# A change to a kernel

A Trainium2 kernel in raw Bass. Each change is traced through the code before it is run; then its result is given, and at the end why.

## The inputs

From the reference program:

~~~python
D_MODEL = 1024
BATCH = 1
SEQ = 128
DEPTH = 2
DEC_BATCH = 1
DEC_SEQ = 512
PAST_LEN = 128
GRID_W = 64
EPS = 1e-6
ROPE_THETA = 10000.0
QBLOCK = 128
NEG_INF = -1e30
NA_HEADS = 6
NA_DH = 64
NA_WIN_R = 8
NA_WIN_C = 16
NA_QB = NA_WIN_C
NA_KB = 2 * NA_WIN_C
NA_WIDTH = NA_HEADS * NA_DH
POOL_WINDOWS = (2, 4, 8, 16)
POOL_G = 64
POOL_WIDTH = POOL_G * len(POOL_WINDOWS)
MLA_HEADS = 6
MLA_NOPE = 64
MLA_ROPE = 32
MLA_QK = MLA_NOPE + MLA_ROPE
MLA_V = 64
MLA_Q_RANK = 256
MLA_KV_RANK = 128
MLA_WIDTH = MLA_HEADS * MLA_V
MIX_WIDTH = NA_WIDTH + POOL_WIDTH + MLA_WIDTH
IN_SPLITS = (NA_WIDTH, NA_WIDTH, NA_WIDTH, POOL_WIDTH, MLA_Q_RANK, MLA_KV_RANK, MLA_ROPE)
IN_WIDTH = sum(IN_SPLITS)
PEER_HEADS = 8
PEER_NKEYS = 128
PEER_NEXP = PEER_NKEYS * PEER_NKEYS
PEER_DKEY = 128
PEER_TOPK = 16
PEER_TOK_BLOCK = 128
kernel_name = 'hybrid_flow_backbone_step'
~~~

The reference program's inputs, by name, type and shape:

~~~text
x_prompt: float32 [1, 128, 1024]
x_sample: float32 [1, 512, 1024]
c: float32 [1, 1024]
cache_nat_k: float32 [1, 2, 128, 6, 64]
cache_nat_v: float32 [1, 2, 128, 6, 64]
cache_mla_ckv: float32 [1, 2, 128, 128]
cache_mla_krope: float32 [1, 2, 128, 32]
c_ctx: float32 [1024]
w_mod: float32 [2, 1024, 6144]
b_mod: float32 [2, 6144]
norm1: float32 [2, 1024]
norm2: float32 [2, 1024]
w_in: float32 [2, 1024, 1824]
na_q_norm: float32 [2, 64]
na_k_norm: float32 [2, 64]
na_rel_bias: float32 [2, 6, 15, 31]
pool_w: float32 [2, 4, 64, 64]
pool_scale: float32 [2, 256]
mla_cq_norm: float32 [2, 256]
mla_ckv_norm: float32 [2, 128]
mla_w_uq: float32 [2, 256, 6, 96]
mla_w_ukv: float32 [2, 128, 6, 128]
mla_q_norm: float32 [2, 96]
mla_k_norm: float32 [2, 96]
w_out: float32 [2, 1024, 1024]
peer_wq: float32 [2, 1024, 1024]
peer_subkeys: float32 [2, 2, 128, 64]
peer_u: float32 [2, 16384, 1024]
peer_v: float32 [2, 16384, 1024]
~~~

## The kernel

This version passes the check below. Parts that the changes do not touch are left out, as marked.

~~~python
import itertools
import numpy as np
import concourse.bass as bass
from concourse import mybir
from contextlib import ExitStack
P = 128
D = 1024
KC = D // P
LAYERS = 2
NB = 5
CTX = NB
NKB = NB + 1
GRID_W, ROWS, STRIP = 64, 8, 16
EPS = 1e-6
HEADS = 6
DH = 64
WIDTH = HEADS * DH
# ... lines 18 to 20 left out
POOL_W = POOL_G * len(POOLS)
QK, ROPE, KVR, QR = 96, 32, 128, 256
PH, NKEYS, TOPK = 8, 128, 16
# ... lines 24 to 31 left out
CHUNK = {f"m{i}": ("mod", 512 * i, 512) for i in range(12)}
CHUNK.update(A=("in", 0, WIDTH), B=("in", WIDTH, WIDTH), C=("in", 2 * WIDTH, WIDTH),
             D=("in", 3 * WIDTH, POOL_W + QR), E=("in", 3 * WIDTH + POOL_W + QR, KVR + ROPE),
# ... lines 35 to 40 stand in the diff
UNITS = LAYERS * NB * PH
BLOCK_ROWS = PH * TOPK
ALL_ROWS = UNITS * TOPK
U_RING, V_RING, DIAGS = 4, 4, 7
# ... lines 45 to 52 left out
def key_blocks(kind, b):
    if b == 0:
        return [0]
    if kind == "mla":
# ... lines 57 to 71 left out
class Steps:
    def __init__(self, sem, steps):
        self.sem, self.no = sem, {step: i + 1 for i, step in enumerate(steps)}
    def at(self, step):
        return self.no[step]
    def done(self, step):
        return self.sem, self.no[step]
class Slots:
    def __init__(self, full, turns):
        self.full, self.n = full, len(full)
        self.turns, self.no = turns, {key: i for i, key in enumerate(turns)}
    def slot(self, key):
        return self.no[key] % self.n
    def before(self, key):
        i = self.no[key]
# ... lines 87 to 89 left out
    def filled(self, key):
        return self.fills(key), self.no[key] // self.n + 1
# ... lines 92 to 94 left out
        self.at, self.turn, self.prior = {}, {}, {}
# ... lines 96 to 104 left out
        self.at[key], self.turn[key] = best, self.count[lead]
        self.prior[key] = [p for p in dict.fromkeys(self.latest[i] for i in best) if p is not None]
# ... lines 107 to 116 left out
    def filled(self, key):
        return self.full[self.lead(key)], self.turn[key]
# ... lines 119 to 121 left out
    kind = step[0]
# ... lines 123 to 136 left out
    kind = step[0]
# ... lines 138 to 145 left out
def modulation(l, first, last):
    out = []
    for m in range(first, last):
        out += [("mrow", l, m)]
        out += [("mcol", l, m)] * (m not in (4, 5, 10, 11))
    return out
def norm1(l, blocks):
    out = []
    for i in range(len(blocks) + 1):
        out += [("nx", "n1", l, b) for b in blocks[i:i + 1]]
        out += [("nT", "n1", l, b) for b in blocks[i - 1:i] if i]
    return out
def heads_of_prompt(l):
    b = 0
    return [("pr", "A", l, b), ("pr", "B", l, b), ("sc", "A", l, b), ("pr", "C", l, b), ("tu", "A", l, b),
            ("sc", "B", l, b), ("pr", "D", l, b), ("tu", "B", l, b), ("sc", "D", l, b), ("pr", "E", l, b),
            ("cq", l, b), ("sc", "E", l, b), ("up", l, b), ("ck", l, b), ("us", l, b), ("kp", l, b), ("uT", l, b),
            ("kv", l, b), ("pd", l, 0, 0), ("py", l, 0, b), ("ks", l, b), ("pd", l, 0, 1), ("py", l, 1, b),
            ("kT", l, b)]
# ... lines 165 to 196 left out
def attention(l, items):
    out = []
    for i in range(len(items) + 2):
        if i < len(items):
            out += [("s", l, *items[i])]
        if 1 <= i <= len(items):
            out += [("pt", l, *items[i - 1])]
        if i >= 2:
            out += [("pv", l, *items[i - 2])]
    return out
def items_of(kind, blocks):
    return [(kind, b, h) for b in blocks for h in range(HEADS)]
# ... lines 209 to 223 left out
def blend(main, other):
    out, j = [], 0
    for i, step in enumerate(main):
        out += [step]
        while j < len(other) and (j + 1) * len(main) <= (i + 1) * len(other):
            out += [other[j]]
            j += 1
    return out + other[j:]
def row_steps(first, end):
    out = []
    for r in range(first, end):
# ... lines 235 to 239 left out
def weave(first, end, mixer):
    total = sum(cost(s) for s in mixer)
    out, i, done, n = [], 0, 0.0, end - first
    for step in row_steps(first, end):
# ... lines 244 to 246 left out
        share = total * (step[1] - first + 1) / n
# ... lines 248 to 252 left out
def prompt_attention(l):
    return attention(l, items_of("mla", GROUP[0]) + items_of("na", GROUP[0]))
def first_sample_block(l):
    return ([("lb", l)] + pooling_of(l, 1) + [("lX", l, 1)]
            + attention(l, items_of("mla", TAILS[1]) + items_of("na", TAILS[1])) + tail(l, 1))
def sample_middle(l):
    return (attention(l, items_of("mla", TAILS[2] + TAILS[3])) + [("lX", l, b) for b in TAILS[2] + TAILS[3]]
            + attention(l, items_of("na", TAILS[2])) + tail(l, 2))
def sample_back(l):
    return attention(l, items_of("na", TAILS[3])) + tail(l, 3)
def first_units(queries):
    return (queries[:1] + [("top", 0)] + queries[1:5] + [("ge", 0)] + queries[5:7] + [("top", 1)] + queries[7:]
            + [("score", 2)])
# ... lines 266 to 274 stand in the diff
    plan += weave(218, 340, sample_back(0))
    plan += [("lv", 1), ("vec", 1), ("lg", 1), ("lc", 1), ("lgb", 1, 0)]
    plan += weave(340, 408, modulation(1, 0, 10))
    plan += weave(408, 592, norm1(1, (0, 1, 2)) + heads_of(1, (0, 1, 2)) + pooling_of(1, 0) + prompt_attention(1)
                  + tail(1, 0) + [("lcv", 1)])
    plan += row_steps(592, 640 + 24) + [("lgb", 1, 1)]
    plan += weave(664, 640 + 94, modulation(1, 10, 12) + norm1(1, (3, 4)) + heads_of(1, (3, 4))
                  + first_sample_block(1))
    plan += weave(734, 858, sample_middle(1))
    plan += weave(858, 980, sample_back(1))
    plan += row_steps(980, ALL_ROWS + V_LAG + 2)
    return plan
def fills_of(step):
    kind = step[0]
    if kind == "vec":
        return [(("vec", step[1]), 1, step), (("subk", step[1]), 1, step)]
# ... lines 291 to 312 left out
    if kind in ("uT", "kT"):
# ... lines 314 to 322 left out
    if kind == "pv" and step[4] == 0:
# ... lines 324 to 343 left out
def build(nc, x_prompt, x_sample, c, c_ctx, cache_nat_k, cache_nat_v, cache_mla_ckv, cache_mla_krope,
# ... lines 345 to 349 left out
    with ExitStack() as ctx:
# ... lines 351 to 357 left out
        def family(name, n):
            return [sem(f"{name}{i}") for i in range(n)]
        XP = sb("x_prompt_block", D)
        HO = sb("h_or_mixed", NB * D)
        NA = sb("na_qkv", 5376)
        ML = sb("mla_qkv_or_x_and_queries", 8832)
        RI = sb("expert_rows", (U_RING + V_RING) * D)
        PQ = sb("first_queries", PH * P)
        WR = sb("weight_ring", SLOTS * KC * 512)
        SC = sb("scratch", 3776)
        GB = sb("bias_or_small_weights", 2304)
# ... lines 369 to 384 left out
        sct = sb("silu_cond", 2 * KC)
        AB = sb("mod_cols", 4 * 16)
# ... lines 387 to 392 left out
        nmax = sb("neg_max", 2)
# ... lines 394 to 403 left out
        def xb(b):
            if b < 2:
                return HO[:, 0:D] if b else XP[:, :]
            at = (0, 3840, 4864)[b - 2]
            return ML[:, at:at + D]
# ... lines 409 to 411 left out
        def pq_of(b):
            lo = (1024, 5888, 6912)[max(b - 2, 0)]
            at = PQ[:, :] if b < 2 else ML[:, lo:lo + D]
            return at.rearrange("p (h t) -> p h t", h=PH)
        def hT(b, k):
# ... lines 417 to 424 stand in the diff
        QM_AT = (3456, 0, 768, 7296, 8064)
        KM_AT = (4224, 2304, 3072, 3840, 4608, 5376)
        VM_AT = (4992, 1536, 1920, 6528, 6912, 6144)
# ... lines 428 to 439 left out
        u_ring = [RI[:, i * D:(i + 1) * D] for i in range(U_RING)]
        v_ring = [RI[:, (U_RING + i) * D:(U_RING + i + 1) * D] for i in range(V_RING)]
# ... lines 442 to 448 left out
        turned = SC[:, 3328:3520].rearrange("p (h e) -> p h e", h=HEADS)
        lat_T = SC[:, 3520:3776].rearrange("p (k t) -> p k t", k=2)
        d_T = [SC[0:POOL_G, 1024:1024 + 2 * n].rearrange("p (g t) -> p g t", g=2) for n in (P, 4 * P)]
# ... lines 452 to 457 stand in the diff
        for name, n in (("cand", 256), ("left2", 256), ("sv", 32), ("si", 32), ("sif", 32), ("tv", 16), ("tj", 16),
                        ("ab", 32), ("abf", 32), ("pick", 32), ("ex", 16), ("flat", 16), ("nmx", 1), ("sum", 1),
                        ("inv", 1)):
# ... lines 461 to 467 left out
        bias = GB[:, :].rearrange("p (h r j) -> p h r j", h=HEADS, r=ROWS)
# ... lines 469 to 473 left out
        plan = whole_order()
        when = {step: i for i, step in enumerate(plan)}
        assert len(when) == len(plan)
        def of_kind(*kinds):
            return [s for s in plan if s[0] in kinds]
        banks = Banks(family("bank_full", 4), family("bank_free", 4))
        for i, step in enumerate(plan):
# ... lines 481 to 490 left out
        for step in plan:
# ... lines 492 to 502 left out
        stats = Slots(family("sums_ready", 4), stat_turns)
        qn_at, qn_prior, in_slot, side = {}, {}, [None] * 3, 0
        for key in qn_turns:
            if key[0] in ("uq", "ukv"):
                side = 1 - side
            i = {"A": 0, "B": 1, "D": 0, "E": 0}.get(key[0], 1 + side)
            qn_at[key], qn_prior[key], in_slot[i] = i, in_slot[i], key
        items = of_kind("s")
        item_no = {s[1:]: i for i, s in enumerate(items)}
# ... lines 512 to 515 left out
        def prior(turns, key, n=1):
            i = turns.index(key)
# ... lines 518 to 524 left out
        def flipped(key):
            k, l, b = key
            return {"A": ("At", l, b), "B": ("Bt", l, b), "D": ("cqt", l, b), "E": ("ckt", l, b),
# ... lines 528 to 533 left out
        def last_part(item):
            return ("pt", *item, len(turn_parts(*item[1:3])) - 1)
        def turned_by_dve(item, part):
            return item[1] == "mla" and item[2] > 0 and part == 0
        chunks, chunk_end = [], {}
        for step in plan:
            ch = chunk_of(step)
            if ch and ch not in chunk_end:
                chunks += [ch]
# ... lines 543 to 549 stand in the diff
            sem(n) for n in ("x_prompt_in", "x_sample_in", "vectors_in", "subkeys_in", "gains_in", "const_in"))
        x_in, x1_in = sem("x_to_norm_in"), sem("x_sample_first_in")
# ... lines 552 to 558 stand in the diff
        ROWS_CLEARED, IDENT_CLEARED, IDENTITY, SKT_CLEARED, IOTA_I, SET_UP = 2, 3, 5, 7, 8, 9
        work_cleared, picker = sem("work_cleared"), sem("picker_step")
        silu_done, vec_cols = sem("silu_done"), sem("vec_cols")
# ... lines 562 to 567 left out
        gained = Steps(sem("gain_applied"), [k for s in plan for k in (
# ... lines 569 to 575 left out
        rope_keys = Steps(sem("rope_keys_copied"), [s[2:] for s in of_kind("pr") if s[1] == "E"])
        values_ready = Steps(sem("mla_values_ready"), [s[1:] for s in of_kind("kp")])
        assembled = Steps(sem("keys_assembled"), [s[1:] for s in of_kind("kv")])
        biased_items = [s[1:] for s in items if s[2] == "na" and s[3] > 0]
# ... lines 580 to 583 left out
        attended = Steps(sem("head_attended"), [s[1:] for s in of_kind("pv") if s[4] < HEADS - 1])
        x_updated = Steps(sem("x_updated"), of_kind("o", "fin"))
        sum_gated = sem("peer_sum_gated")
        u_in, v_in = family("u_row_in", U_RING), family("v_row_in", V_RING)
# ... lines 588 to 593 left out
        top_ready, gexp_ready = sem("top_ready"), sem("gate_exp_ready")
        topk_step, steps_allowed = sem("topk_step"), sem("steps_allowed")
        def position(key):
# ... lines 597 to 603 stand in the diff
            if step[0] == "pr":
                return banks.filled(step[1:])
            return banks.filled(step)
# ... lines 607 to 613 left out
        def head_done(item):
            if item[3] == HEADS - 1:
                return banks.filled(("pv", *item[:3]))
            return attended.done(item)
# ... lines 618 to 621 left out
        v_place = {r: (i, no) for i, turns in enumerate(v_turns) for no, r in enumerate(turns)}
        def v_buffer(row):
            i = v_place[row][0]
            return v_ring[i] if i < V_RING else u_ring[i - V_RING]
# ... lines 626 to 628 left out
        def v_landed(row):
            i, no = v_place[row]
            earlier = 0 if i < V_RING else ALL_ROWS // U_RING
            return v_fills(row), 16 * (earlier + no + 1)
# ... lines 633 to 635 left out
        def all_v_done(row):
            last_pe = max(r for r in pe_rows if r <= row)
            theirs = [r for r in added.no if r <= row]
            return [summed.done(last_pe)] + ([added.done(theirs[-1])] if theirs else [])
        block = ctx.enter_context(nc.Block())
        @block.sync
        def _(sp):
            def weights(no):
# ... lines 644 to 660 stand in the diff
                for a, n, src in ((V_BMOD, 48, b_mod[l]), (V_N1, KC, norm1[l]), (V_N2, KC, norm2[l]),
                                  (V_CQ, 2, mla_cq_norm[l]), (V_CTX, KC, c_ctx), (V_C, KC, c)):
                    sp.dma_start(rows[l][a:a + n, :], src.rearrange("(j p) -> j p", p=P)).then_inc(vectors_in, 16)
                for a, src in ((V_NQ, na_q_norm[l]), (V_NK, na_k_norm[l])):
                    sp.dma_start(rows[l][a:a + 1, :].rearrange("o (h e) -> o h e", h=2),
                                 src.partition_broadcast(2).unsqueeze(0)).then_inc(vectors_in, 16)
# ... lines 667 to 670 left out
            def load_prompt():
                sp.dma_start(XP[:, :], x_prompt).then_inc(xp_in, 16)
            def load_gains(l):
                if l:
                    sp.wait_ge(mask_added.sem, mask_added.at([k for k in biased_items if k[0] == l - 1][-1]))
                    sp.wait_ge(*banks.filled(("pv", l - 1, "na", NB - 1)))
                for a, n, src in ((G_NQ, DH, na_q_norm), (G_NK, DH, na_k_norm), (G_MQ, QK, mla_q_norm),
                                  (G_MK, QK, mla_k_norm), (G_CKV, KVR, mla_ckv_norm), (G_POOL, POOL_W, pool_scale)):
                    sp.dma_start(gains[:, a:a + n], src[l].partition_broadcast(P)).then_inc(gains_in, 16)
# ... lines 680 to 684 left out
            def load_gate_bias(l, which):
                if l:
                    sp.wait_ge(*x_updated.done(("fin", NB - 1) if which else ("o", 0, NB - 1, 1)))
                at = (3 * which + 2) * D
                sp.dma_start(gate_rows[:, which * D:(which + 1) * D],
                             b_mod[l, at:at + D].partition_broadcast(P)).then_inc(gate_bias_in[which], 16)
# ... lines 691 to 693 left out
            def load_cached(l):
                if l:
                    sp.wait_ge(*banks.filled(("pv", l - 1, "na", NB - 1)))
                sp.dma_start(ckc[:, :], cache_nat_k[l]).then_inc(cached_in, 16)
# ... lines 698 to 704 stand in the diff
                    sp.dma_start(HO[:, b * D:(b + 1) * D], x_sample[(b - 1) * P:b * P, :]).then_inc(x_in, 16)
            def load_x(l, b):
                if b == 1:
# ... lines 708 to 712 left out
                if b == 2:
                    sp.wait_ge(*banks.filled(("pv", l, "mla", NB - 1)))
# ... lines 715 to 717 left out
            def load_bias(l):
                sp.wait_ge(*banks.filled(("ukv", l, CTX)))
                sp.wait_ge(*roped.done(("ukv", l, NB - 1)))
                for h in range(HEADS):
                    for r in range(ROWS):
                        src = bass.AP(tensor=rel_bias.tensor,
                                      offset=RB_PAD + (l * HEADS + h) * RB + (WIN_R - 1 - r) * (2 * WIN_C - 1) - STRIP,
                                      ap=[[2 * WIN_C - 1, ROWS], [1, STRIP], [1, SPAN]])
                        sp.dma_start(bias[:, h, r, :], src).then_inc(bias_in, 16)
            def store_keys(ch, l, b):
# ... lines 728 to 730 left out
                if ch == "E" and b == 0:
                    sp.wait_ge(*gained.done(("E", l, 0)))
                    sp.dma_start(new_ckv[l], qn(("E", l, 0))[:, 0:KVR]).then_inc(latent_out, 16)
# ... lines 734 to 739 left out
            def store_block(n):
# ... lines 741 to 743 left out
                sp.wait_ge(*x_updated.done(("fin", n)))
                if l == 0:
                    sp.dma_start(x_mid[(b - 1) * P:b * P, :], HO[:, b * D:(b + 1) * D]).then_inc(x_stored[b - 1], 16)
# ... lines 747 to 753 stand in the diff
                if step[0] in does:
                    does[step[0]](*step[1:])
                if step in next_chunk:
                    weights(next_chunk[step])
# ... lines 758 to 764 left out
        def _(pool):
# ... lines 766 to 782 left out
            def rstd(key, n, mul, add):
# ... lines 784 to 788 left out
                pool.wait_ge(stat_biased, rstd_ready.at(key))
# ... lines 790 to 793 left out
            def project(ch, l, b):
                if ch != "C":
                    n, mul, add = {"A": (HEADS, 1.0, DH * EPS), "B": (HEADS, 1.0 / DH, EPS),
                                   "D": (1, 1.0 / QR, EPS), "E": (1, 1.0 / KVR, EPS)}[ch]
# ... lines 798 to 802 left out
            def rope(key):
                if not 1 <= key[2] < NB:
                    return
                b, done = key[2], roped.at(key)
# ... lines 807 to 809 left out
                for s in range(2):
                    src = v.rearrange("p h (a s i) -> p h a s i", a=2, s=2)[:, :, :, 1 - s, :]
# ... lines 812 to 838 left out
            def expert_row(r):
# ... lines 840 to 843 left out
                if 0 <= v < ALL_ROWS:
                    i, no = v_place[v]
                    if no:
                        pool.wait_ge(*v_done(v_turns[i][no - 1]))
# ... lines 848 to 852 left out
            does = {"nx": norm, "pr": project, "up": queries_up, "kv": keys_up, "us": rope_queries,
# ... lines 854 to 858 left out
        def _(sc):
            a_ = nc.scalar
            def vectors(l):
                if l == 0:
                    sc.wait_ge(vec_cols, 1)
                    a_.activation(sct[:, :], cols[:, V_CTX:V_END], ACT.Silu).then_inc(silu_done, 1)
# ... lines 865 to 867 left out
            def norm(k, l, b):
                key = (k, l, b)
                stat_free(key)
                if k == "n2":
# ... lines 872 to 876 left out
                    src, junk = xb(b), xn2
                elif b == 0:
# ... lines 879 to 883 left out
                    src, junk = xb(0), HO[:, 0:D]
                else:
# ... lines 886 to 896 left out
                    src, junk = HO[:, b * D:(b + 1) * D], xn1(l, b)
                a_.activation(junk, src, ACT.Square, accum_out=stat_cols(stat, key, 1)).then_inc(stats.fills(key), 1)
            def mod_row_evac(l, m):
# ... lines 900 to 903 left out
                a_.activation(mod_row, bank(key), ACT.Copy).then_inc(banks.frees(key), 1)
            def norm_evac(k, l, b):
# ... lines 906 to 911 left out
                for j in range(4):
                    kk = 4 + j
                    ga, sh = a0 + 2 * kk + cnd, a0 + 16 + 2 * kk + cnd
                    ins = a_.activation(hT(b, kk), bank(key)[:, j * P:(j + 1) * P], ACT.Identity,
                                        bias=AB[:, sh:sh + 1], scale=AB[:, ga:ga + 1])
# ... lines 917 to 920 left out
            def project(ch, l, b):
                key = (ch, l, b)
                if ch == "C":
                    sc.wait_ge(*banks.filled(key))
                    a_.activation(v_na(b), bank(key)[:, 0:WIDTH], ACT.Copy).then_inc(banks.frees(key), 1)
                    return
                squares_free(key)
                if ch in "AB":
                    sc.wait_ge(*banks.filled(key))
                    a_.activation(sq[:, 0:WIDTH], bank(key)[:, 0:WIDTH], ACT.Square).then_inc(squares.sem, 1)
# ... lines 931 to 933 left out
                lo, n = (POOL_W, QR) if ch == "D" else (0, KVR)
                a_.activation(sq[:, 0:n], bank(key)[:, lo:lo + n], ACT.Square,
                              accum_out=stat_cols(stat, key, 1)).then_inc(stats.fills(key), 1)
            def turn(ch, l, b):
# ... lines 938 to 967 left out
            def heads_evac(name, l, b, tile):
                for part, (h0, h1) in enumerate(((0, 4), (4, 6))):
                    key = (name, l, b, part)
                    sc.wait_ge(*banks.filled(key))
                    a_.activation(tile[:, h0:h1, :],
# ... lines 973 to 980 left out
            def latent_keys(l, b):
# ... lines 982 to 984 left out
                a_.activation(lat_T[:, 0, :], bank(key)[:, 0:P], ACT.Copy).then_inc(banks.frees(key), 1)
            def values(l, b):
# ... lines 987 to 989 left out
                for a in range(2):
                    ins = a_.activation(v_mla(b)[:, 3 * a:3 * a + 3, :], v3[:, a, :, DH:], ACT.Copy)
                ins.then_inc(values_ready.sem, 1)
            def key_squares(l, b):
# ... lines 994 to 996 left out
                a_.activation(sq, qn(key), ACT.Square).then_inc(squares.sem, 1)
            def pooled(l, grp, g):
                key = ("pd", l, grp, g)
                if g:
                    sc.wait_ge(*banks.filled(("py", l, 0, GROUP[grp][-1])))
# ... lines 1002 to 1007 left out
                if grp:
                    a_.activation(d_T[1], pair(key)[0:POOL_G, :, :], ACT.Copy).then_inc(banks.frees(key), 1)
                else:
                    a_.activation(d_T[0], bank(key)[0:POOL_G, 0:2 * P].rearrange("p (g t) -> p g t", g=2),
                                  ACT.Copy).then_inc(banks.frees(key), 1)
            def exponentials(l, kind, b, h):
                item = (l, kind, b, h)
                key, i, rkey = ("s", *item), item_no[item], (l, kind, b)
                n = len(key_blocks(kind, b)) * P
                if i >= 2:
                    sc.wait_ge(*banks.filled(last_part(item_name(i - 2))))
                if h == 0 and rss.before(rkey):
                    sc.wait_ge(*inv_ready.done(rss.before(rkey)))
# ... lines 1021 to 1027 stand in the diff
                i = item_no[item]
                for part, (lo, hi) in enumerate(turn_parts(kind, b)):
                    if not turned_by_dve(item, part):
                        key = ("pt", *item, part)
# ... lines 1032 to 1038 stand in the diff
                if prior(ot_turns, (l, b)):
                    sc.wait_ge(*banks.filled(("o", *prior(ot_turns, (l, b)), 1)))
                for part in range(2):
                    key = ("ot", l, b, part)
                    sc.wait_ge(*banks.filled(key))
                    a_.activation(o_T[:, 4 * part:4 * part + 4, :], bank(key).rearrange("p (k t) -> p k t", k=4),
                                  ACT.Copy).then_inc(banks.frees(key), 1)
            def queries_evac(l, t, h):
                key, n = ("q", l, t, h), len(TAILS[t])
                sc.wait_ge(*banks.filled(key))
                if n == 1:
# ... lines 1050 to 1054 left out
                    a_.activation(dst, bank(key)[:, 0:P], ACT.Copy).then_inc(banks.frees(key), 1)
                else:
# ... lines 1057 to 1059 left out
                    a_.activation(dst, bank(key)[:, 0:n * P].rearrange("p (b t) -> p b t", b=n),
                                  ACT.Copy).then_inc(banks.frees(key), 1)
            def gate_exp(unit):
                sc.wait_ge(top_ready, unit + 1)
                a_.activation(tk["ex"], tk["tv"], ACT.Exp, bias=tk["nmx"],
                              accum_out=tk["sum"]).then_inc(gexp_ready, 1)
            def gelu(unit):
                e = unit % 2
                sc.wait_ge(u_done, (unit + 1) * TOPK)
                a_.activation(gel[:, e * TOPK:(e + 1) * TOPK], dots[:, e * TOPK:(e + 1) * TOPK],
                              ACT.Gelu_apprx_tanh).then_inc(gelu_ready, 1)
            def diagonal(row):
# ... lines 1072 to 1074 left out
                no = summed.at(row) - 1
                if no >= DIAGS:
                    sc.wait_ge(*summed.done(pe_rows[no - DIAGS]))
                col, at = unit % 2 * TOPK + k, no % DIAGS
                a_.activation(diags[:, at * P:(at + 1) * P], ident[:, :], ACT.Copy,
                              scale=wgt[:, col:col + 1]).then_inc(diag_ready, 1)
            def expert_row(r):
# ... lines 1082 to 1091 left out
                if past >= 0 and past % BLOCK_ROWS == BLOCK_ROWS - 1:
# ... lines 1093 to 1098 left out
                    a_.activation(block_sum[:, :], acc[:, :], ACT.Copy).then_inc(sum_copied, 1)
            does = {"vec": vectors, "nx": norm, "nT": norm_evac, "mrow": mod_row_evac, "pr": project, "tu": turn,
# ... lines 1101 to 1108 left out
        def _(dve):
            v_ = nc.vector
            def heads(ap, n=HEADS):
# ... lines 1112 to 1127 left out
            def mod_cols(l, m):
# ... lines 1129 to 1133 left out
                dve.wait_ge(*banks.freed(("vec", l)))
# ... lines 1135 to 1156 left out
            def norm(k, l, b):
                key = (k, l, b)
                dve.wait_ge(*rstd_ready.done(key))
                if k == "n2":
                    dst, src = xn2, xb(b)
                elif b == 0:
                    dst, src = xn1(l, 0), xb(0)
                else:
                    dst, src = xn1(l, b), HO[:, b * D:(b + 1) * D]
                v_.tensor_scalar(dst, src, stat_cols(rst, key, 1), None, ALU.mult).then_inc(tokens_scaled.sem, 1)
# ... lines 1167 to 1219 left out
            def scale(ch, l, b):
# ... lines 1221 to 1223 left out
                if ch in "AB":
                    rows_ = heads(qn(key)[:, 0:WIDTH])
                    per_head(key, rows_, heads(bank(key)[:, 0:WIDTH]), 0, HEADS).then_inc(banks.frees(key), 1)
# ... lines 1227 to 1231 left out
                lo, n = (POOL_W, QR) if ch == "D" else (0, KVR)
# ... lines 1233 to 1250 left out
            def assemble(l, b):
# ... lines 1252 to 1264 left out
                v_.tensor_copy(km[:, :, DH:], kr).then_inc(assembled.sem, 1)
                head_sums(key, heads(sq))
            def scale_keys(l, b):
                key = ("ukv", l, b)
                km = heads(qn(key))
# ... lines 1270 to 1281 left out
            def score_maxima(l, kind, b, h):
                item = (l, kind, b, h)
                key, i = ("s", *item), item_no[item]
# ... lines 1285 to 1287 left out
                if kind == "na" and b > 0:
# ... lines 1289 to 1291 left out
                    first = strips[0] - (b - 1) + 1
                    m = len(strips)
                    loc = s2[:, 0:m * P].rearrange("p (m r j) -> p m r j", m=m, r=ROWS)
                    bv = bass.AP(tensor=GB, offset=h * ROWS * SPAN + SPAN - 1 - STRIP * first,
                                 ap=[[2304, P], [-STRIP, m], [SPAN, ROWS], [-1, STRIP]])
                    v_.tensor_tensor(loc, loc, bv, ALU.add).then_inc(bias_added.sem, 1)
                    mo = (b - 1) * SPAN + STRIP * first
                    mv = masks[:, mo:mo + STRIP * m].rearrange("p (m j) -> p m j", m=m).unsqueeze(2)
                    dve.wait_ge(*bias_added.done(item))
                    v_.tensor_tensor(loc, loc, mv.broadcast_to([P, m, ROWS, STRIP]),
                                     ALU.add).then_inc(mask_added.sem, 1)
                    dve.wait_ge(*mask_added.done(item))
                if i >= 2:
                    dve.wait_ge(*banks.freed(("s", *item_name(i - 2))))
                v_.tensor_reduce(nmax[:, i % 2:i % 2 + 1], s2[:, 0:n], AX.X, ALU.max,
                                 negate=True).then_inc(maxima.sem, 1)
            def turn_probs(l, kind, b, h):
                item = (l, kind, b, h)
                i = item_no[item]
                for part, (lo, hi) in enumerate(turn_parts(kind, b)):
                    if turned_by_dve(item, part):
                        key = ("pt", *item, part)
# ... lines 1314 to 1320 stand in the diff
                if h < HEADS - 1:
                    return
                key, rkey = ("pv", l, kind, b), (l, kind, b)
                at = HEADS * rss.slot(rkey)
                dve.wait_ge(*banks.filled(key))
                v_.reciprocal(rinv[:, :], rsum[:, at:at + HEADS]).then_inc(inv_ready.sem, 1)
                dve.wait_ge(*inv_ready.done(rkey))
                a0 = b * D + (0 if kind == "na" else WIDTH + POOL_W)
                v_.tensor_tensor(heads(HO[:, a0:a0 + WIDTH]), heads(bank(key)[:, 0:WIDTH]),
                                 rinv[:, :].unsqueeze(2).broadcast_to([P, HEADS, DH]),
# ... lines 1331 to 1349 left out
            def topk(unit):
# ... lines 1351 to 1363 left out
                src = [tk["scores"][:, p * NKEYS:(p + 1) * NKEYS] for p in range(2)]
# ... lines 1365 to 1367 left out
                v_.max(sv[0][:, 0:8], src[0])
                step(v_.max(sv[1][:, 0:8], src[1]))
                yield
                after_step()
                for p in range(2):
                    v_.match_replace(left[p], sv[p][:, 0:8], src[p], -3.0e38)
# ... lines 1374 to 1448 left out
            def weights(unit):
                mine = slice(unit % 2 * TOPK, (unit % 2 + 1) * TOPK)
                dve.wait_ge(gates_ready, unit + 1)
                dve.wait_ge(gelu_ready, unit + 1)
                v_.tensor_tensor(wgt[:, mine], gel[:, mine], gate_st[:, of_unit(unit)],
                                 ALU.mult).then_inc(weights_ready, 1)
# ... lines 1455 to 1465 left out
            def add_row(row):
                unit, k = divmod(row, TOPK)
                col = unit % 2 * TOPK + k
                first = added.no.get(row - 2) is None
# ... lines 1470 to 1508 left out
            does = {"vec": vectors, "mcol": mod_cols, "mrow": gate_row, "nx": norm, "nT": norm_evac, "pr": project, "pp": pool_part, "sc": scale,
# ... lines 1510 to 1516 left out
        def _(pe):
            t_ = nc.tensor
# ... lines 1519 to 1541 left out
            def mod_rows(l, m):
# ... lines 1543 to 1546 left out
                pe.wait_ge(*chunk_in(ch))
# ... lines 1548 to 1565 left out
            def project(name, l, b):
                key, ch = (name, l, b), (l, name, pass_of(l, b))
                n, lo = CHUNK[name][2], POOL_W if name == "D" and pooled_later(l, b) else 0
                wt, dst = chunk_view(chunk_no[ch]), empty(key)
                pe.wait_ge(*chunk_in(ch))
# ... lines 1571 to 1576 left out
            def pool_part(l, b):
                key, ch = ("pp", l, b), (l, "D", 1)
                wt, dst = chunk_view(chunk_no[ch]), empty(key)
                pe.wait_ge(*chunk_in(ch))
# ... lines 1581 to 1583 left out
            def turn(ch, l, b):
# ... lines 1585 to 1636 left out
            def pool_sums(l, grp, g):
                key = ("pd", l, grp, g)
                empty(key)
                pe.wait_ge(*pool_in_ready.done((l, GROUP[grp][-1])))
# ... lines 1641 to 1647 left out
                else:
                    ch, dst = (l, f"P{g}", 1), pair(key)
                    wt = chunk_view(chunk_no[ch])
                    pe.wait_ge(*chunk_in(ch))
                    for i in range(2):
                        wg = 2 * g + i
                        for m in range(4):
                            ins = t_.matmul(dst[0:POOL_G, i, :], pool_in[:, m, wg * POOL_G:(wg + 1) * POOL_G],
                                            wt[:, 4 * i + m, :], start=m == 0, stop=m == 3)
                ins.then_inc(banks.fills(key), 1)
            def pooled(l, g, b):
# ... lines 1659 to 1662 left out
                for i in range(2):
                    wg = 2 * g + i
                    ins = t_.matmul(dst[:, i * POOL_G:(i + 1) * POOL_G], d_T[grp][:, i, i0:i0 + P],
                                    poolw[0:POOL_G, wg * POOL_G:(wg + 1) * POOL_G], start=True, stop=True)
                ins.then_inc(banks.fills(key), 1)
            def scores(l, kind, b, h):
# ... lines 1669 to 1672 left out
                if h == 0 and b == GROUP[grp][0]:
                    if kind == "mla":
                        for part in range(2):
                            for q in GROUP[grp]:
# ... lines 1677 to 1679 left out
                    else:
                        for q in GROUP[grp]:
# ... lines 1682 to 1685 left out
                lo = 0 if kind == "mla" else DH * (h % 2)
                if kind == "mla":
                    lhs, n, tile, pick = qm_tile(b)[:, h, :], QK, km_tile, h
                else:
                    lhs, n, tile, pick = qn_tile(b)[lo:lo + DH, h // 2, :], DH, kn_tile, h // 2
# ... lines 1691 to 1695 left out
                for col, first, m in spans:
                    ins = t_.matmul(dst[:, col:col + m * P], lhs, tile(first, m)[lo:lo + n, :, pick, :], start=True,
                                    stop=True)
                ins.then_inc(banks.fills(key), 1)
            def turn_probs(l, kind, b, h):
                item = (l, kind, b, h)
# ... lines 1702 to 1708 stand in the diff
                for part in range(len(turn_parts(kind, b))):
                    pe.wait_ge(*banks.freed(("pt", *item, part)))
                if h == 0 and b == GROUP[grp][0]:
                    if kind == "mla":
                        pe.wait_ge(*values_ready.done((l, CTX if grp else 0)))
                    else:
                        for q in GROUP[grp]:
                            pe.wait_ge(*banks.freed(("C", l, q)))
                        if grp:
                            pe.wait_ge(cached_v_in, 16 * (l + 1))
# ... lines 1719 to 1725 stand in the diff
                for kind in ("mla", "na"):
                    pe.wait_ge(*banks.freed(("pv", l, kind, b)))
                for g in range(2):
# ... lines 1729 to 1731 left out
            def gate(which, l, b, j):
# ... lines 1733 to 1735 left out
                at = which * D + j * 512
                t_.matmul(dst, pick[:, cnd:cnd + 1].broadcast_to([P, P]), gate_rows[:, at:at + 512],
                          start=True, stop=True).then_inc(banks.fills(key), 1)
            def mixer_out(l, b, j):
                key, ch = ("o", l, b, j), (l, f"o{j}", tail_of(b))
                gate(0, l, b, j)
                wt, dst = chunk_view(chunk_no[ch]), empty(key)
                pe.wait_ge(*banks.freed(("ot", l, b, 0)))
                pe.wait_ge(*banks.freed(("ot", l, b, 1)))
                pe.wait_ge(*chunk_in(ch))
                for kk in range(KC):
                    ins = t_.matmul(dst, o_T[:, kk, :], wt[:, kk, :], start=kk == 0, stop=kk == KC - 1)
                ins.then_inc(banks.fills(key), 1)
            h_blocks = HO[:, :].rearrange("p (b k t) -> p b k t", b=NB, k=KC)
            def queries(l, t, h):
                key, ch, blocks = ("q", l, t, h), (l, f"q{h // 4}", t), TAILS[t]
                wt, dst = chunk_view(chunk_no[ch]), empty(key)
# ... lines 1753 to 1756 left out
                pe.wait_ge(*chunk_in(ch))
                for kk in range(KC):
                    ins = t_.matmul(dst[:, 0:len(blocks) * P], wt[:, kk, (h % 4) * P:(h % 4 + 1) * P],
                                    h_blocks[:, blocks[0]:blocks[-1] + 1, kk, :], start=kk == 0, stop=kk == KC - 1)
                ins.then_inc(banks.fills(key), 1)
            def peer_scores(unit):
# ... lines 1763 to 1767 left out
                t_.matmul(dst[:, 0:2 * NKEYS], pq_of(b)[:, h, :], skT[l][:, :], start=True,
# ... lines 1769 to 1773 left out
            def expert_row(r):
                unit, k = divmod(r, TOPK)
                if r < ALL_ROWS and r % BLOCK_ROWS == 0:
                    pe.wait_ge(u_done, r)
                    for kk in range(KC):
# ... lines 1779 to 1781 left out
                if 0 <= row < ALL_ROWS and not added_by_dve(row):
                    n, first = divmod(row, BLOCK_ROWS)
                    if first == 0 and n:
                        pe.wait_ge(sum_copied, n)
                    pe.wait_ge(diag_ready, summed.at(row))
                    pe.wait_ge(*v_landed(row))
                    at = (summed.at(row) - 1) % DIAGS
# ... lines 1789 to 1795 left out
            does = {"vec": vectors, "mrow": mod_rows, "mcol": mod_columns, "nT": block_turn, "pr": project, "pp": pool_part, "tu": turn,
# ... lines 1797 to 1803 left out
def _tables():
    def pooling(n):
        t = np.arange(n)
        out = np.zeros((len(POOLS), n, n), np.float32)
        for i, w in enumerate(POOLS):
            lo, hi = np.clip(t - w // 2, 0, n), np.clip(t + (w - w // 2), 0, n)
# ... lines 1810 to 1813 left out
    at = (np.arange(ROWS)[None, :, None] * GRID_W + np.arange(4)[:, None, None] * STRIP
# ... lines 1815 to 1874 left out
~~~

## The check

Each version is built for the chip and then run in the instruction-level simulator with its race detector on. The run must end, and the outputs must be finite and agree with the reference within bounds. A version can fail by a data race, a semaphore race, a deadlock, NaN or inf, wrong values, a read of memory that it has not written, or a refusal by the build. The simulator fills memory that was never written with NaN and refuses most reads of bytes that still belong to an earlier tile.

## Change 1, to the kernel above

~~~diff
--- before.py
+++ after.py
@@ -35,6 +35,7 @@
              P0=("pool", 0, 0), P1=("pool", 1, 0), o0=("out", 0, 512), o1=("out", 512, 512),
              q0=("q", 0, 512), q1=("q", 512, 512))
 SLOTS = 2
+HEAD_CHUNKS = (2, 3)
 MOD_TILES = 4
 GROUP = ((0,), (1, 2, 3, 4))
 TAILS = ((0,), (1,), (2,), (3, 4))
@@ -266,9 +267,14 @@
 def whole_order():
     square, turn = norm1(0, GROUP[0])
     end = tail(0, 0)
-    plan = [("lv", 0), ("w0",), ("lxp",), ("vec", 0), ("lgb", 0, 0), ("lgb", 0, 1), ("lg", 0), ("k0",), ("lc", 0)]
-    plan += [square] + modulation(0, 0, 2) + [("lx",)] + modulation(0, 2, 4) + [turn] + heads_of_prompt(0)
-    plan += blend(prompt_attention(0), modulation(0, 4, 10) + norm1(0, GROUP[1]))
+    heads = heads_of_prompt(0)
+    first, second = heads[:heads.index(("sc", "E", 0, 0))], heads[heads.index(("sc", "E", 0, 0)):]
+    attended = attention(0, items_of("na", GROUP[0]) + items_of("mla", GROUP[0]))
+    cut = attended.index(("s", 0, "mla", 0, 0))
+    plan = [("w0", 0), ("lv", 0), ("w0", 1), ("lxp",), ("w0", 2), ("w0", 3), ("vec", 0), ("lg", 0)]
+    plan += [square] + modulation(0, 0, 2) + [("k0",), ("lx",), ("lgb", 0, 0)] + modulation(0, 2, 4) + [turn] + first
+    plan += [("lc", 0)] + blend(blend(second, attended[:cut]), norm1(0, GROUP[1])) + [("lgb", 0, 1)]
+    plan += blend(attended[cut:], modulation(0, 4, 10))
     plan += [("lcv", 0)] + end[:-PH] + first_units(end[-PH:])
     plan += weave(0, 92, heads_of(0, GROUP[1]) + first_sample_block(0))
     plan += weave(92, 218, modulation(0, 10, 12) + sample_middle(0))
@@ -417,8 +423,9 @@
             return HO[:, b * D + k * P:b * D + (k + 1) * P]
         mixed = hT
         def chunk_view(no, n=512):
-            s = no % SLOTS
-            return WR[:, s * KC * 512:(s + 1) * KC * 512].rearrange("p (k n) -> p k n", k=KC)[:, :, 0:n]
+            s = HEAD_CHUNKS.index(no) if no in HEAD_CHUNKS else turn_no[no] % SLOTS
+            at = (RI if no in HEAD_CHUNKS else WR)[:, s * KC * 512:(s + 1) * KC * 512]
+            return at.rearrange("p (k n) -> p k n", k=KC)[:, :, 0:n]
         QN_AT = (2304, 0, 768, 3456, 4224)
         KN_AT = (2688, 1536, 1920, 2304, 2688, 3072)
         VN_AT = (3072, 384, 1152, 3840, 4608, 4992)
@@ -452,6 +459,12 @@
         prob = [SC[:, 640 * i:640 * (i + 1)] for i in range(2)]
         prob_T = [SC[:, 1280 + 640 * i:1280 + 640 * (i + 1)].rearrange("p (k q) -> p k q", k=5) for i in range(2)]
         mod_row = SC[:, 2560:3072]
+        head_prob = u_ring[0:2]
+        head_prob_T = [u_ring[2 + i][:, 0:640].rearrange("p (k q) -> p k q", k=5) for i in range(2)]
+        def probs(item):
+            return (prob if item[0] or item[2] else head_prob)[item_no[item] % 2]
+        def turned_probs(item):
+            return (prob_T if item[0] or item[2] else head_prob_T)[item_no[item] % 2]
         o_T = SC[:, 0:D].rearrange("p (k t) -> p k t", k=KC)
         gated = SC[:, 2048:2560]
         tk, t_o = {}, 512
@@ -543,7 +556,9 @@
             if ch:
                 chunk_end[ch] = step
         chunk_no = {ch: i for i, ch in enumerate(chunks)}
-        next_chunk = {chunk_end[ch]: i + SLOTS for i, ch in enumerate(chunks) if i + SLOTS < len(chunks)}
+        in_ring = [i for i in range(len(chunks)) if i not in HEAD_CHUNKS]
+        turn_no = {no: i for i, no in enumerate(in_ring)}
+        next_chunk = {chunk_end[chunks[no]]: after for no, after in zip(in_ring, in_ring[SLOTS:])}
         ends = [when[chunk_end[ch]] for ch in chunks]
         assert all(ends[i] < ends[i + 1] for i in range(len(ends) - 1))
         xp_in, xs_in, vectors_in, subkeys_in, gains_in, const_in = (
@@ -552,7 +567,7 @@
         gate_bias_in = family("gate_bias_in", 2)
         cached_in, cached_v_in, small_in, bias_in = (
             sem(n) for n in ("cached_in", "cached_v_in", "small_in", "bias_in"))
-        weights_in = family("weights_in", SLOTS)
+        weights_in, head_weights_in = family("weights_in", SLOTS), family("head_weights_in", len(HEAD_CHUNKS))
         k_out, v_out, latent_out, y_out = (sem(n) for n in ("k_out", "v_out", "latent_out", "y_out"))
         x_stored = family("x_stored", 4)
         setup = sem("setup")
@@ -597,7 +612,10 @@
             unit = key[1]
             return when[("row", (unit - 3) * TOPK + TOPK - 1)] if unit > 2 else -1
         def chunk_in(ch):
-            return weights_in[chunk_no[ch] % SLOTS], 16 * (chunk_no[ch] // SLOTS + 1)
+            no = chunk_no[ch]
+            if no in HEAD_CHUNKS:
+                return head_weights_in[HEAD_CHUNKS.index(no)], 16
+            return weights_in[turn_no[no] % SLOTS], 16 * (turn_no[no] // SLOTS + 1)
         def multiplied(step):
             if step[0] == "mrow":
                 return banks.filled(("r", *step[1:]))
@@ -644,17 +662,14 @@
                 l, name, _ = chunks[no]
                 matrix, first, n = CHUNK[name]
                 arrays = {"mod": w_mod, "in": w_in, "out": w_out, "q": peer_wq}
-                if no >= SLOTS:
-                    sp.wait_ge(*multiplied(chunk_end[chunks[no - SLOTS]]))
+                if no not in HEAD_CHUNKS and turn_no[no] >= SLOTS:
+                    sp.wait_ge(*multiplied(chunk_end[chunks[in_ring[turn_no[no] - SLOTS]]]))
                 if matrix == "pool":
                     dst, src = chunk_view(no), t_pool[:, 8 * first:8 * first + 8, :]
                 else:
                     dst = chunk_view(no, n)
                     src = arrays[matrix][l, :, first:first + n].rearrange("(k p) n -> p k n", p=P)
-                sp.dma_start(dst, src).then_inc(weights_in[no % SLOTS], 16)
-            def first_weights():
-                for no in range(SLOTS):
-                    weights(no)
+                sp.dma_start(dst, src).then_inc(chunk_in(chunks[no])[0], 16)
             def load_vectors(l):
                 if l == 0:
                     sp.wait_ge(setup, ROWS_CLEARED)
@@ -698,7 +713,8 @@
                 sp.dma_start(ckvc[:, :], cache_mla_ckv[l]).then_inc(cached_in, 16)
                 sp.dma_start(krope[:, CTX * ROPE:], cache_mla_krope[l]).then_inc(cached_in, 16)
             def load_cached_values(l):
-                sp.wait_ge(*banks.filled(("pv", l, "na", 0)))
+                for kind in ("mla", "na"):
+                    sp.wait_ge(*banks.filled(("pv", l, kind, 0)))
                 sp.dma_start(v_na(CTX), cache_nat_v[l]).then_inc(cached_v_in, 16)
             def load_sample():
                 for b in GROUP[1]:
@@ -747,7 +763,7 @@
                 else:
                     dst = y_prompt if b == 0 else y_sample[(b - 1) * P:b * P, :]
                     sp.dma_start(dst, xb(b)).then_inc(y_out, 16)
-            does = {"w0": first_weights, "lv": load_vectors, "lxp": load_prompt, "lg": load_gains, "lgb": load_gate_bias,
+            does = {"w0": weights, "lv": load_vectors, "lxp": load_prompt, "lg": load_gains, "lgb": load_gate_bias,
                     "k0": load_constants, "lc": load_cached, "lcv": load_cached_values, "lx": load_sample, "lX": load_x, "lb": load_bias,
                     "sc": store_keys, "pr": store_values, "st": store_block}
             for step in plan:
@@ -1021,7 +1037,7 @@
                 sc.wait_ge(*maxima.done(item))
                 at = HEADS * rss.slot(rkey) + h
                 src = bank(key) if n <= 512 else wide(key)
-                a_.activation(prob[i % 2][:, 0:n], src[:, 0:n], ACT.Exp, bias=nmax[:, i % 2:i % 2 + 1],
+                a_.activation(probs(item)[:, 0:n], src[:, 0:n], ACT.Exp, bias=nmax[:, i % 2:i % 2 + 1],
                               accum_out=rsum[:, at:at + 1]).then_inc(banks.frees(key), 1)
             def turn_probs(l, kind, b, h):
                 item = (l, kind, b, h)
@@ -1032,7 +1048,7 @@
                         if i >= 2:
                             sc.wait_ge(*head_done(item_name(i - 2)))
                         sc.wait_ge(*banks.filled(key))
-                        a_.activation(prob_T[i % 2][:, lo:hi, :],
+                        a_.activation(turned_probs(item)[:, lo:hi, :],
                                       bank(key)[:, 0:(hi - lo) * P].rearrange("p (k q) -> p k q", q=P),
                                       ACT.Copy).then_inc(banks.frees(key), 1)
             def mixed_turn(l, b):
@@ -1314,7 +1330,7 @@
                         if i >= 2:
                             dve.wait_ge(*head_done(item_name(i - 2)))
                         dve.wait_ge(*banks.filled(key))
-                        v_.tensor_copy(prob_T[i % 2][:, lo:hi, :],
+                        v_.tensor_copy(turned_probs(item)[:, lo:hi, :],
                                        bank(key)[:, 0:(hi - lo) * P].rearrange("p (k q) -> p k q", q=P)
                                        ).then_inc(banks.frees(key), 1)
             def head_values(l, kind, b, h):
@@ -1702,7 +1718,7 @@
                 pe.wait_ge(*banks.freed(("s", *item)))
                 for part, (lo, hi) in enumerate(turn_parts(kind, b)):
                     transposes(("pt", *item, part),
-                               [prob[item_no[item] % 2][:, k * P:(k + 1) * P] for k in range(lo, hi)])
+                               [probs(item)[:, k * P:(k + 1) * P] for k in range(lo, hi)])
             def head_values(l, kind, b, h):
                 item, key, grp = (l, kind, b, h), ("pv", l, kind, b), group_of(b)
                 dst = empty(key) if h == 0 else bank(key)
@@ -1719,7 +1735,7 @@
                 blocks = key_blocks(kind, b)
                 for k, kb in enumerate(blocks):
                     val = v_mla(kb)[:, h, :] if kind == "mla" else v_na(kb)[:, h * DH:(h + 1) * DH]
-                    ins = t_.matmul(dst[:, h * DH:(h + 1) * DH], prob_T[item_no[item] % 2][:, k, :], val,
+                    ins = t_.matmul(dst[:, h * DH:(h + 1) * DH], turned_probs(item)[:, k, :], val,
                                     start=k == 0, stop=k == len(blocks) - 1)
                 ins.then_inc(banks.fills(key) if h == HEADS - 1 else attended.sem, 1)
             def mixed_turn(l, b):
~~~

### Trace

1. Hunks in order.
 - `HEAD_CHUNKS = (2, 3)`: a constant for chunk numbers.
 - `whole_order`: `w0` gets an argument and is four steps; `lgb`, `k0` and `lc` move; prompt attention of layer 0 runs na before mla; the second half of the prompt heads is blended with na attention and `norm1(0, GROUP[1])`; modulation 4..9 is blended with the rest.
 - `chunk_view`: chunks 2, 3 go to `RI`, others to `WR` by `turn_no`.
 - `head_prob`, `head_prob_T`, `probs`, `turned_probs`: probabilities of layer 0, block 0 live in `u_ring[0..3]`.
 - `in_ring`, `turn_no`, `next_chunk`, `head_weights_in`, `chunk_in`, `weights`: ring bookkeeping and semaphores.
 - `load_cached_values`: waits for both `pv` kinds.
 - Five uses of `prob`/`prob_T` become calls.

2. Chunk numbers. The first eight modulation rows and columns come first in the plan, so chunks 0..3 are m0..m3, then A, B, C, D, E as 4..8. `in_ring` = 0, 1, 4, 5, 6, ...; `turn_no` = 0, 1, 2, 3, 4. Chunk 4: slot 0, count 16*(2//2+1) = 32. Chunk 5: slot 1, count 32. Chunk 6: slot 0, count 48. `next_chunk` maps end of 0 to 4, end of 1 to 5, end of 4 to 6. `weights(4)` waits `multiplied(chunk_end[chunks[in_ring[0]]])`, that is chunk 0, whose slot it takes. The last entries end with `zip`, which stops at the shorter list. Each slot is refilled after its previous reader, with one DMA in flight on its semaphore. This closes.

3. Initial loads. `("w0", 0)`..`("w0", 3)` each call `weights(no)`. For 0 and 1, `turn_no[no] >= SLOTS` is false; for 2 and 3, `no not in HEAD_CHUNKS` is false and `turn_no` is not looked up. Increments go to `weights_in[0]`, `weights_in[1]`, `head_weights_in[0]`, `head_weights_in[1]`, and readers of 2 and 3 wait 16. The steps are distinct, so `assert len(when) == len(plan)` holds for them. No chunk is loaded twice, since 2 and 3 are absent from `next_chunk` values.

4. Space in `RI`. It is (4+4)*1024 = 8192 columns. Chunk 2 takes 0..4095, chunk 3 takes 4096..8191, exactly full. `head_prob` is columns 0..1023 and 1024..2047; `head_prob_T` is 2048..2687 and 3072..3711. Bounds hold, and n is 128 for block 0 because `key_blocks` gives `[0]`.

5. Does the first probability write meet readers of chunk 2? ScalarE writes after `sc.wait_ge(*maxima.done(item))`; the maxima follow the scores of PE, which come after the m2 matmuls. The Trainium skill says matmuls start and complete in program order, so those reads are over. The landing of chunk 2 was awaited by PE before its matmul. Closed.

6. Do expert-row gathers meet head probabilities or chunk 3? Rows start in `weave(0, 92, ...)`, after `first_units`. A row index needs unit 0's top-k, which needs queries, the mixed block and `banks.freed(("pv", l, kind, b))` for both kinds. That DVE read waits for `banks.filled(key)`, raised by the last `pv` matmul. All reads of `head_prob_T`, and the earlier transposes of `head_prob`, precede it. The gather's exact wait is left out, but its indices cannot exist earlier.

7. Reuse inside the head. Item 0 uses buffer 0, item 1 buffer 1, item 2 buffer 0 after `banks.filled(last_part(item_name(0)))`; the turned copy waits `head_done(item_name(i - 2))`. Item 11 is the last head item (6 na, 6 mla). Item 12 changes to `prob[0]` at `SC` 0..639. Its write follows a later PE score fill, so PE reads of `o_T` in `SC` 0..1023 are over. All five users test the same `item[0] or item[2]`, with `item = (l, kind, b, h)`. No reader mixes old and new names.

8. Does na attention start before its inputs exist? `first` ends before `("sc", "E", 0, 0)` and holds `tu A`, `tu B` and `pr C`. So queries, keys and values of na are made. `attended[:cut]` stops before the first mla score, and `kT`, the end of `second`, comes before that. `kp` for the mla values is in `second` too. PE also waits for `values_ready`. No forward wait is visible.

9. Does `second` overwrite scratch that na attention reads? `d_T[0]` is `SC` 1024..1279, `turned` 3328..3519, `lat_T` 3520..3775. The old `prob[1]` at 640..1279 would collide with `d_T`, but `head_prob` is outside `SC`. `mod_row` at 2560..3071 is written only before `first` and after `cut`.

10. `NA` layout. Prompt na tiles start at 2304, 2688, 3072 and end at 3456. The prompt mla offsets 3456, 4224, 4992 give ranges up to 5376, apparently in `NA`. These are disjoint from prompt na. `v_na(CTX)` at 4992..5375 would overlap the prompt mla values if they are in `NA`; with mla now last, an na-only wait would race. The changed `load_cached_values` waits for both kinds, which closes it. In layer 1 both also precede `lcv`.

11. Do sample Q/K/V writes overlap the prompt mla tiles, e.g. `QN_AT[3]` = 3456? Their evacuations wait for a PE fill issued after the whole prompt attention, so PE's in-order completion covers them.

12. HO block 0. na output writes `HO` 0..383, formerly normalised tokens. The `pv` for h=5 comes after `pr E` on PE, and DVE waits for that fill. All projections of block 0 are finished.

13. The pending `pv` bank. It is open from h=0 to h=5 while `second` and norms take banks. The allocator's lines are left out; it is driven by the plan, and the earlier plan also blended other fills into open `pv` groups. What remains is the printed rule of `prior` waits. No cycle can be shown.

14. Moved loads. `k0` now sits behind SP's `weights(4)` and `weights(5)`, which wait for PE's m0 and m1. If those matmuls needed constants, SP would deadlock. The printed inputs are `silu_done`, `vec_cols`, and chunks; `vectors_in` and gains are loaded before. The full waits of `mod_rows` and `mod_columns` are left out. `lgb 0 0` is before modulation 4, 5 and `lgb 0 1` before 10, 11. `lc` is before `heads_of(0, GROUP[1])`. No printed line needs them sooner.

15. `norm1(0, GROUP[1])` uses `xn1`, whose address is left out. It used to coexist with `prob` and `prob_T`. Whether it touches `RI` cannot be read. The modulation values it needs come from chunks 0..3, already done; `lx` is also before it.

16. Weighing: no certain fault follows from the printed lines. The riskiest new access is the use of `RI` for weights and probabilities; steps 5 and 6 close it through PE order and the top-k dependency. The cached-value overlap is closed by the second wait. Remaining doubt lies in left-out aliases of `RI` and waits on constants. The forecast is that the version passes.

Verdict before the run: it passes the check (chance of passing: 74 in 100).

### Result

The version passed the check.

## Why change 1 passed

A near version failed with a data race:

~~~text
RaceCondition: Single-core race (core 0)
WRITE(na_qkv) without proper synchronization with prior op READ(na_qkv) which is PE instruction #260, but this WRITE is only synchronized with PE instructions through #259. The current op is SDMA packets on HWDGE queue of SP (qSPDynamicHW) engines 0,1,2,3,4,5,6,7,8,9,10,11,12,13,14,15 (#52 on engine 0).
Prior Instruction I-26298 :  PE Matmult wait:S[bank_free2]>=19 out=[dt.float32@work_set+256:[[2048, 128], [1, 64]]] in=[dt.float32@na_qkv_set+5248:[[5376, 128], [1, 64]], dt.float32@expert_rows_set+2048:[[8192, 128], [1, 128]]] start_tensor_calc=True stop_tensor_calc=True tile_size=(128, 128) tile_position=(0, 0)  update:S[head_attended]++1
[cut]
~~~

From that version to this one:

~~~diff
--- before.py
+++ after.py
@@ -714,5 +714,6 @@
                 sp.dma_start(krope[:, CTX * ROPE:], cache_mla_krope[l]).then_inc(cached_in, 16)
             def load_cached_values(l):
-                sp.wait_ge(*banks.filled(("pv", l, "na", 0)))
+                for kind in ("mla", "na"):
+                    sp.wait_ge(*banks.filled(("pv", l, kind, 0)))
                 sp.dma_start(v_na(CTX), cache_nat_v[l]).then_inc(cached_v_in, 16)
             def load_sample():
~~~

The riskiest place is the load of cached na values, `v_na(CTX)`, which starts at column 4992 of `NA` and spans 384 columns, 4992 to 5375. Prompt mla values use the same columns (`VM_AT[0]` is 4992). Before the change, prompt attention ran mla first, so one wait on `("pv", l, "na", 0)` covered both: the Trainium skill says matmuls complete in program order. `whole_order` now runs na first in layer 0, so that wait no longer covers the mla matmuls. The loop `for kind in ("mla", "na")` restores the cover, and in layer 1, still mla first, it also holds.

The near version has only the na wait, and its message names the pair. The write is SP's DMA into `na_qkv`. The read is PE #260 at `na_qkv_set+5248`, which is 4992 + 4*64, mla head 4. Its other operand, `expert_rows_set+2048`, is `head_prob_T[0]`, matching item 10 (6 + 4, even). The cover through #259 probably comes from SP's other waits in the blended plan. The deciding rule comes from the code and the message: the DMA must wait for the last reader of the bytes it overwrites.

The weights and probabilities in `RI` stay ordered by PE completion and by the top-k dependency of the gathers.

The trace in hindsight. Step 10 decided it: it found the 4992 to 5375 overlap, said that "an na-only wait would race", and closed it with the two-kind wait. The near run confirms both, and its `na_qkv_set+5248` confirms the guess "apparently in `NA`". One reason in step 9 is false: it says that the old `prob[1]` would collide with `d_T`, but with n = 128 for block 0 (step 4) only columns 640 to 767 would be written, and `d_T[0]` starts at 1024. Its conclusion stands, since `head_prob` is outside `SC`. Steps 6, 13, 14 and 15 rested partly on left-out lines: the gather's exact wait, the bank allocator, the modulation waits and the address of `xn1`. The pass settles these for the simulated run: no cycle in the banks, no deadlock from the later `k0`, and no race reported on `RI`. Step 16 ranked the `RI` reuse as riskiest and called the cached-value overlap closed by the second wait; the near run shows what that wait prevents. Behaviour on a chip was not run.

To carry over. When a plan swaps the order of two groups of matmuls, find each DMA whose single wait on the formerly last group also covered the other, and check that it now waits for the last reader of the bytes it overwrites.
